# A change to a kernel

A Trainium2 kernel in raw Bass. Each change is traced through the code before it is run; then its result is given, and at the end why.

## The inputs

From the reference program:

~~~python
D_MODEL = 1024
BATCH = 1
SEQ = 256
DEPTH = 1
DEC_BATCH = 1
DEC_SEQ = 64
PAST_LEN = 256
CHUNK = 64
QBLOCK = 128
RMS_EPS = 1e-6
SSM_GROUPS = 32
SSM_GROUP_CH = 16
SSM_WIDTH = SSM_GROUPS * SSM_GROUP_CH
SSM_STATE = 64
DT_MIN = 0.001
DT_MAX = 0.1
MLA_HEADS = 8
QK_NOPE = 64
QK_ROPE = 32
QK_HEAD = QK_NOPE + QK_ROPE
V_HEAD = 64
Q_LORA = 384
KV_LORA = 256
ROPE_BASE = 10000.0
MLA_WIDTH = MLA_HEADS * V_HEAD
MEM_TOKENS = 256
MEM_HEADS = 4
MEM_HEAD = 128
MEM_WIDTH = MEM_HEADS * MEM_HEAD
N_BRANCHES = 3
IN_WIDTH = SSM_WIDTH + Q_LORA + KV_LORA + QK_ROPE + MEM_WIDTH + N_BRANCHES * D_MODEL
N_EXPERT_GROUPS = 4
EXPERTS_PER_GROUP = 8
N_EXPERTS = N_EXPERT_GROUPS * EXPERTS_PER_GROUP
TOP_K_IN_GROUP = 2
EXPERT_FF = 256
kernel_name = "hybrid_s5_mla_memxattn_hiermoe_stream_step"
~~~

The reference program's inputs, by name, type and shape:

~~~text
x_prompt: float32 [1, 256, 1024]
x_sample: float32 [1, 64, 1024]
cache_mla_ckv: float32 [1, 1, 256, 256]
cache_mla_kpe: float32 [1, 1, 256, 32]
cache_ssm_re: float32 [1, 1, 32, 64]
cache_ssm_im: float32 [1, 1, 32, 64]
cache_mem_k: float32 [1, 1, 256, 4, 128]
cache_mem_v: float32 [1, 1, 256, 4, 128]
mem_prompt: float32 [1, 256, 1024]
g_attn: float32 [1, 1024]
w_in: float32 [1, 1024, 4768]
ssm_a_re: float32 [1, 32, 64]
ssm_a_im: float32 [1, 32, 64]
ssm_log_dt: float32 [1, 32]
ssm_b_re: float32 [1, 32, 64, 16]
ssm_b_im: float32 [1, 32, 64, 16]
ssm_c_re: float32 [1, 32, 16, 64]
ssm_c_im: float32 [1, 32, 16, 64]
ssm_d: float32 [1, 512]
w_glu: float32 [1, 512, 2048]
g_qlat: float32 [1, 384]
w_uq: float32 [1, 384, 768]
g_kvlat: float32 [1, 256]
w_ukv: float32 [1, 256, 1024]
g_qn: float32 [1, 96]
g_kn: float32 [1, 96]
w_o_mla: float32 [1, 512, 1024]
g_mem: float32 [1, 1024]
w_mem_kv: float32 [1, 1024, 1024]
g_mqn: float32 [1, 128]
g_mkn: float32 [1, 128]
w_o_mem: float32 [1, 512, 1024]
w_out: float32 [1, 1024, 1024]
g_ffn: float32 [1, 1024]
w_rg: float32 [1, 1024, 4]
b_rg: float32 [1, 4]
w_re: float32 [1, 1024, 32]
b_re: float32 [1, 4, 8]
w_e1: float32 [1, 32, 1024, 256]
w_e3: float32 [1, 32, 1024, 256]
w_e2: float32 [1, 32, 256, 1024]
~~~

## The kernel

This version passes the check below. Parts that the changes do not touch are left out, as marked.

~~~python
import math
from contextlib import ExitStack
import numpy as np
import concourse.bass as bass
from concourse import mybir
F32 = mybir.dt.float32
I32 = mybir.dt.int32
ALU = mybir.AluOpType
ACT = mybir.ActivationFunctionType
AX = mybir.AxisListType
D = 1024
KD = D // 128
SEQ, DEC, PAST, MEMT = 256, 64, 256, 256
TOK = SEQ + DEC
TILES = [(0, 128), (128, 128), (256, 64)]
NT = len(TILES)
# ... lines 17 to 46 left out
    at, out = 0, {}
# ... lines 48 to 120 left out
def attention_order(units):
    last = len(units) - 1
    for n in range(len(units) + 3):
# ... lines 124 to 127 left out
        if n <= last:
            yield "S", n
# ... lines 130 to 136 left out
def middle():
# ... lines 138 to 163 left out
    def attention(kind, units, each):
        for step, m in attention_order(units):
# ... lines 166 to 171 left out
            if step == "S":
# ... lines 173 to 238 left out
TAIL = [("wout", 0, 0), ("wout", 1, 0), ("wout", 2, 0), ("wout", 0, 1), ("yT", 0), ("wout", 1, 1), ("route", 0),
        ("wout", 2, 1), ("wout", 2, 2), ("yT", 1), ("wout", 1, 2), ("route", 1), ("wout", 0, 2), ("yT", 2), ("route", 2)]
# ... lines 241 to 294 left out
    def mark(self, ins, sem=None, by=1):
# ... lines 296 to 302 left out
def build(nc, a, o, scratch):
    ctx = ExitStack()
    with ctx:
# ... lines 306 to 332 left out
        (h2,), _ = place(at4, ("h2", [128, NT, D]))
# ... lines 334 to 340 left out
        (yb, S, Sg, xT), at_routes = place(at5 + size(yT.shape), ("yb", [128, 2, D // 2]), ("S", [128, NT, 128]), ("Sg", [128, NT, 128]),
# ... lines 342 to 363 left out
        (early,), at11 = place(at10, ("early", [128, NEARLY]))
        (trig, wB, wC, rotA, rotB, hS, tab0), at12 = place(
            at11, ("trig", [128, 2, GP, BASE]), ("wB", [128, 2, 4, 128]), ("wC", [128, 2, 4, 128]),
            ("rotA", [128, 2, TOK]), ("rotB", [128, 2, TOK]), ("hS", [128, STATES, 2, TOK]), ("tab0", [128, 2, TOK]))
        tabs = (tab0, tab1)
        (finrow,), _ = place(at11, ("finrow", [GP, 4, 128]))
        (hT, oTmem, oTmla), at13 = place(at12, ("hT", [128, KD, TOK]), ("oTmem", [128, 4, TOK]), ("oTmla", [128, 4, TOK]))
        (gsmall,), _ = place(at12 + size(hT.shape) + size(oTmem.shape), ("gsmall", [128, QL + KVL + 2 * QK + 2 * MD]))
        late = max(at13, at8 + 4 * 16384 + 5 * 8192)
        (uT, gelu, mtmp, mergedT, *W), at14 = place(late, ("uT", [128, 4, TOK]), ("gelu", [128, 2, TOK]), ("mtmp", [128, 2, TOK]),
                                                    ("mergedT", [128, KD, TOK]), *[(f"W{i}", [128, WSLOT]) for i in range(WSLOTS)])
        gsig = gelu
        (crossed0,), crossed_end = place(at4 + size(bbar.shape) + size(btmp.shape), ("crossed0", [128, 2, TOK]))
        (crossed1,), _ = place(late + size(uT.shape) + size(gelu.shape), ("crossed1", [128, 2, TOK]))
        assert crossed_end <= at4 + 10240
        def crossed(t):
            return (crossed0, crossed1)[t // 2][:, t % 2, :]
        (s5raw, dtraw), _ = place(late + 10240, ("s5raw", [GP, 5, 128]), ("dtraw", [GP, 2]))
        E13, E2 = [None] * UPS, [None] * DOWNS
        at = at8
        for kind, n in (("up", 0), ("up", 1), ("down", 0), ("down", 1), ("up", 2), ("up", 3), ("down", 2), ("down", 3), ("down", 4)):
            if kind == "up":
                (E13[n],), at = place(at, (f"E13_{n}", [128, 2, KD, FF]))
            else:
                (E2[n],), at = place(at, (f"E2_{n}", [128, 2, D]))
        (E2[6],), _ = place(at0 + size([128, D]), ("E2_6", [128, 2, D]))
        (E2[5], E13[4], E13[5], E13[6]), at15 = place(late, ("E2_5", [128, 2, D]), *[(f"E13_{n}", [128, 2, KD, FF]) for n in (4, 5, 6)])
        PS = ctx.enter_context(nc.psum_tensor("PS", [128, 8, 512], F32))
        BU, YB = 5, 7
        LAST_RANKS = len(UNITS) % RING
        AB, ROWS, Y = LAST_RANKS, 5, 6
        HT = slice(256, 384)
        SUM = dict(zip(SUMS, [UNIT_NO[key] % RING for key in (LAST_WOUT[NT - 1], ("yT", 2, 0), ("yT", 2, 1), ("route", 2))] + [YB]))
        assert len({AB, ROWS, Y, *SUM.values()}) == 8
        def const(name, rows_=128):
            x, y = CONST[name] if name in CONST else EARLY[name]
            return (cst if name in CONST else early)[0:rows_, x:y]
        ident = const("ident")
        rope = const("rope").rearrange("p (n c d) -> p n c d", n=3, c=2)
        g_ql = gsmall[:, 0:QL]
        g_kv = gsmall[:, QL:QL + KVL]
        o1 = QL + KVL
        g_qn, g_kn = gsmall[:, o1:o1 + QK], gsmall[:, o1 + QK:o1 + 2 * QK]
        g_mq, g_mk = gsmall[:, o1 + 2 * QK:o1 + 2 * QK + MD], gsmall[:, o1 + 2 * QK + MD:]
        names = """x0_loaded x1_loaded x2_loaded x_again gx_loaded params_loaded ident_loaded const_loaded early_loaded warm_ready gains_loaded mem_loaded s5_loaded cache_loaded
            gffn_loaded router_loaded psum_full emptied_act emptied_dve sums_ready rstd_ready h_ready mem_ready
            s5_raw_ready s5_scaled s5_mag_ready s5_reduced s5_sin_ready s5_den s5_rden s5_padded s5_angles s5_trig turn_tables
            bu_full bu_free h_state y_full y_skipped y_square y_inner y_tanh z_ready finals_copied finals_full
            finals_out ql_ready ck_ready qm_ready mk_ready scores_max sums_inverted shares_ready kq_ready gcol_ready gcol_loaded merged h2_ready
# ... lines 413 to 419 stand in the diff
        down_loaded = [sem(f"down_loaded{i}") for i in range(DOWNS)]
        def bank(key):
            return PS[:, UNIT_NO[key] % RING, :]
        def emptied_at(n):
            who = UNITS[n][1]
            return s["emptied_" + who], sum(1 for _, w in UNITS[:n + 1] if w == who)
        def chunk(name, kt, cols):
            return W[SLOT_OF[CHUNK_NO[name]]][:, 0:kt * cols].rearrange("p (k n) -> p k n", k=kt)
        def chunk_view(name):
            _, kt, cols = CHUNKS[CHUNK_NO[name]]
            return chunk(name, kt, cols)
        def chunk_source(name):
            w_in = a["w_in"][0].rearrange("(p k) n -> p k n", k=KD)
            w_mem = a["w_mem_kv"][0].rearrange("(p k) n -> p k n", k=KD)
            dst = chunk_view(name)
            cols = CHUNKS[CHUNK_NO[name]][2]
            first = {"u0": C_U, "u1": C_U + 256, "ql": C_QL, "kv": C_KV, "qm0": C_QM, "qm1": C_QM + 256}
            if name in first:
                return [(dst, w_in[:, :, first[name]:first[name] + cols])]
            if name[:2] in ("mk", "mv"):
                c = (512 if name[1] == "v" else 0) + 256 * int(name[2])
                return [(dst, w_mem[:, :, c:c + cols])]
            if name == "ukv":
                return [(dst, a["w_ukv"][0].rearrange("(k p) n -> p k n", p=128))]
            if name == "uq":
                return [(dst, a["w_uq"][0].rearrange("(k p) n -> p k n", p=128))]
            d0, nd = groups_of(name)[int(name[-1])]
            if name.startswith("gate"):
                c = C_GATE + D * {"A": BRANCH_A, "B": BRANCH_B, "C": BRANCH_C}[name[4]] + 128 * d0
                return [(dst, w_in[:, :, c:c + cols])]
            if name.startswith("out"):
                w = a["w_o_mem"] if name[3] == "C" else a["w_o_mla"]
                return [(dst, w[0].rearrange("(k p) n -> p k n", p=128)[:, :, 128 * d0:128 * d0 + cols])]
            if name.startswith("glu"):
                w = a["w_glu"][0].rearrange("(k p) n -> p k n", p=128)
                n = 128 * nd
                return [(dst[:, :, 0:n], w[:, :, 128 * d0:128 * d0 + n]),
                        (dst[:, :, n:2 * n], w[:, :, D + 128 * d0:D + 128 * d0 + n])]
            w = a["w_out"][0].rearrange("(k p) n -> p k n", p=128)
            return [(dst, w[:, :, 128 * d0:128 * d0 + cols])]
        DMAS_OF = [len(chunk_source(c[0])) for c in CHUNKS]
        def chunk_loaded_at(name):
            n = CHUNK_NO[name]
            return chunk_loaded[SLOT_OF[n]], 16 * sum(DMAS_OF[m] for m in range(n + 1) if SLOT_OF[m] == SLOT_OF[n])
        e13_src = [a["w_e1"][0].rearrange("e (p k) n -> p e k n", k=KD), a["w_e3"][0].rearrange("e (p k) n -> p e k n", k=KD)]
        e2_src = a["w_e2"][0].rearrange("e (p j) n -> p e j n", j=2)
        xp, xs = a["x_prompt"][0], a["x_sample"][0]
        block = ctx.enter_context(nc.Block())
        @block.sync
        def _(sp):
            st = Steps(sp, None)
            stored = []
            def store(dst, src):
                stored.append(st.mark(sp.dma_start(dst, src), s["stored"], 16))
# ... lines 474 to 536 left out
            sp.wait_ge(s["psum_full"], UNIT_NO["mla", "S", len(MLA_UNITS) - 1] + 1)
# ... lines 538 to 544 left out
            def load_up(e):
                for k0, k1 in ((0, KD),) if e < NE - 1 else ((0, LAST_K), (LAST_K, KD)):
                    for n in range(2):
                        sp.dma_start(E13[e % UPS][:, n, k0:k1, :], e13_src[n][:, e, k0:k1, :])                            .then_inc(up_loaded[e % UPS] if k0 == 0 else s["last_up_loaded"], 16)
            def load_down(e):
                for j0, j1 in ((0, 2),) if e < NE - 1 else ((0, 1), (1, 2)):
                    sp.dma_start(E2[e % DOWNS][:, j0:j1, :], e2_src[:, e, j0:j1, :])                        .then_inc(down_loaded[e % DOWNS] if j0 == 0 else s["last_down_loaded"], 16)
# ... lines 552 to 567 left out
            st.after(stored[-1])
# ... lines 569 to 577 left out
            sp.wait_ge(s["merged"], KD)
# ... lines 579 to 589 left out
            for n, (sem_, value) in enumerate(((s["first_gates"], 1), (s["ab_full"], 1))):
# ... lines 591 to 593 left out
            sp.wait_ge(s["seeded"], 1)
# ... lines 595 to 617 left out
            with sp.If(teams > 0):
                sp.wait_ge(s["y_mm"], PAIRS)
                with sp.Fori(0, OV_TEAMS) as i:
                    sp.wait_ge(s["ov_done"], i + 1)
# ... lines 622 to 627 left out
                sp.wait_ge(s["ov_done"], OV_TEAMS + 1)
# ... lines 629 to 635 left out
            st.after(stored[-1])
        @block.tensor
        def _(pe):
            mm = nc.tensor.matmul
# ... lines 640 to 650 left out
            def emptied(key):
                pe.wait_ge(*emptied_at(UNIT_NO[key]))
            def warmed(times):
                for _ in range(times):
                    mm(PS[:, YB, 0:256], wB[:, 0, 0, :], wB[:, 0, 1:3, :], start=True, stop=True)
# ... lines 656 to 667 left out
            def u_part(m, f, n):
                w, out = use("u0"), bank(("u", m))
                for k in range(KD):
                    ins = mm(out[:, f:f + n], w[:, k, 128 * m:128 * m + 128], hT[:, k, f:f + n], start=(k == 0), stop=(k == KD - 1))
                return ins
            def feature_major(key, w, cols, rhs, kt):
                out = begin(key)
                for k in range(kt):
                    ins = mm(out[:, 0:TOK], w[:, k, cols:cols + 128], rhs[:, k, :], start=(k == 0), stop=(k == kt - 1))
                end(ins)
            def token_major(key, w, c0, cols, lhs, f, n, kt, blocks=None):
                out = begin(key)
                for k in range(kt):
                    if blocks is not None:
                        pe.wait_ge(blocks, k + 1)
                    for r, part in column_parts(n, cols):
                        ins = mm(out[r:r + n, 0:part.stop - part.start], lhs[:, k, f:f + n], w[:, k, c0 + part.start:c0 + part.stop],
# ... lines 685 to 695 left out
            emptied(("xT", 0, 0))
            emptied(("xT", 0, 1))
# ... lines 698 to 701 left out
            emptied(("xT", 2, 0))
            emptied(("xT", 2, 1))
# ... lines 704 to 715 left out
            def projection(name, t):
                if (name, t) == ("mk0", 0):
                    emptied(("memT", 1, 1))
# ... lines 719 to 728 left out
            def s5_y(t):
# ... lines 730 to 732 left out
                for c in range(2):
                    for n in range(4):
                        r = 32 * n
                        ins = mm(PS[r:r + 32, YB, 0:TOK], wC[:, c, t, r:r + 32], hS[:, (4 * t + n) % STATES, c, :], start=(c == 0), stop=(c == 1))
                        if c == 1:
                            ins.then_inc(s["y_full"], 1)
            def s5_turn(q):
                t, r = q // 4, 32 * (q % 4)
                if q == 0:
                    emptied(("s5T", 3))
# ... lines 743 to 745 left out
                mm(PS[:, BU, 0:TOK], wB[r:r + 32, 0, t, :], uT[r:r + 32, t, :], start=True, stop=True)
                mm(PS[:, BU + 1, 0:TOK], wB[x:x + 32, 1, t, :], crossed(t)[x:x + 32], start=True, stop=True).then_inc(s["bu_full"], 1)
# ... lines 748 to 765 left out
            def attention(kind, units, step, m):
                    mem_ = kind == "mem"
                    if (step, m) == ("S", 0):
                        emptied(("mkT", 0, 1) if mem_ else ("kqT", len(KQ_UNITS) - 1))
# ... lines 770 to 776 left out
                    if step == "S":
                        for x in range(nh):
                            for c in range(parts):
# ... lines 780 to 785 left out
                                ins = mm(out[n * c:n * c + n, nk * x:nk * x + nk], lhs, rhs, start=True, stop=True)
                        end(ins)
                    elif step == "PT":
# ... lines 789 to 796 left out
                    else:
                        emptied((kind, "PT", m))
                        across_ = 1 if mem_ else 2
                        for i in range(heads // across_):
                            for b, rows_ in enumerate(kb):
                                for r in range(across_):
# ... lines 803 to 810 left out
                                    ins = mm(out[w * r:w * r + w, n * i:n * i + n], values, PT[0:rows_, m % 2, at:at + n],
# ... lines 812 to 830 left out
            def latents_up(m):
                what, j, half = KQ_UNITS[m]
                if m == 0:
                    emptied(("ckT", 4))
# ... lines 835 to 848 left out
            def branch(kind, d):
# ... lines 850 to 854 left out
                else:
                    if d == 0:
                        emptied(("mem", "O", len(MEM_UNITS) - 1) if kind == "outC" else ("mla", "O", len(MLA_UNITS) - 1))
# ... lines 858 to 866 left out
            for kind, *which in MIDDLE:
                if kind in ("mem", "mla"):
                    attention(kind, MEM_UNITS if kind == "mem" else MLA_UNITS, *which)
                elif kind in run:
                    run[kind](*which)
                elif kind.startswith(("gate", "out")):
                    branch(kind, *which)
                elif kind in CHUNK_NO:
                    projection(kind, *which)
                elif kind == "last_y":
                    s5_y(GP // 4 - 1)
            pe.wait_ge(s["z_ready"], 4)
            for g, (d0, nd) in enumerate(DGROUPS):
                for d in range(d0, d0 + nd):
                    w = use(f"glu{g}")
                    feature_major(("glug", d), w, 128 * (nd + d - d0), uT, 4)
                    feature_major(("gluv", d), w, 128 * (d - d0), uT, 4)
            def rows_turned(t):
                n = TILES[t][1]
                emptied(LAST_WOUT[t])
                for g in range(2):
                    out = begin(("yT", t, g))
                    for k in range(4):
                        ins = nc.tensor.transpose(out[:, k * n:k * n + n], X[0:n, t, 4 * g + k::KD], ident[0:n, 0:n])
                    end(ins)
            def route(t):
                n = TILES[t][1]
                emptied(("yT", t, 1))
                if t == 0:
                    pe.wait_ge(s["router_ready"], 1)
                out = begin(("route", t))
                for k in range(KD):
                    ins = mm(out[0:n, 0:NG + NE], yT[:, k, 0:n], wr[:, k, :], start=(k == 0), stop=(k == KD - 1))
                end(ins)
            both = Ek[:, 2]
            def first_ranks():
                pe.wait_ge(s["onehot_ready"], 1)
                pe.wait_ge(s["const_loaded"], 16)
                mm(PS[:, YB, 0:NE], const("upper"), both[:, 0, :], start=True, stop=True).then_inc(s["rank_full"], 1)
            def next_ranks():
                pe.wait_ge(s["onehot_ready"], 2)
                mm(PS[:, YB, NE:2 * NE], const("upper"), both[:, 1, :], start=True, stop=False)
                mm(PS[:, YB, NE:2 * NE], const("ones"), both[:, 0, :], start=False, stop=True).then_inc(s["rank_full"], 1)
            def counted():
                for t in range(NT - 1):
                    mm(PS[:, LAST_RANKS, 0:2 * NE], const("ones"), both[:, t:t + 1, :].broadcast_to([128, 2, NE]), start=(t == 0), stop=False)
            def last_ranks():
                pe.wait_ge(s["onehot_ready"], NT)
                mm(PS[:, LAST_RANKS, 0:NE], const("upper", DEC), both[0:DEC, 2, :], start=False, stop=False)
                mm(PS[:, LAST_RANKS, NE:2 * NE], const("ones", DEC), both[0:DEC, 2, :], start=False, stop=True).then_inc(s["rank_full"], 1)
            def warming(out, cols):
                mm(PS[:, out, 0:cols], ident, h2[:, 0, 0:cols], start=True, stop=True)
            def seed(n):
                t, cs = SUMS[n]
                rows_ = TILES[t][1]
                for c in cs:
                    r = 64 * c if len(cs) > 1 else 0
                    ins = mm(PS[r:r + rows_, SUM[SUMS[n]], :], ident[0:rows_, 0:rows_], X[0:rows_, t, 512 * c:512 * c + 512],
                             start=True, stop=False)
                return ins
# ... lines 927 to 934 stand in the diff
                return range(4 * h, 4 * h + 4)
# ... lines 936 to 941 stand in the diff
            def choose(g, h, ks):
                if ks[0] == 0:
                    pe.wait_ge(s["chosen"], g + NT)
                    pe.wait_ge(s["weights_ready"], g)
                elif ks[0] == 4:
                    pe.wait_ge(s["xt_ready"], 2 * g + 1)
                ins = x_products(ROWS, h, ks, range(NT))
                if ks[-1] % 4 == 3:
                    ins.then_inc(s["xt_full"], 1)
            for kind, *which in TAIL:
                if kind == "wout":
                    g, t = which
                    f, n = TILES[t]
                    token_major((kind, g, t), use(f"wout{g}"), 0, 128 * DGROUPS[g][1], mergedT, f, n, KD,
                                s["merged"] if (kind, g, t) == TAIL[0] else None)
                elif kind == "yT":
                    if which[0] == NT - 1:
                        choose_first(0, 0, (0, 1))
                        next_ranks()
# ... lines 961 to 969 stand in the diff
                choose_first(1, h)
# ... lines 971 to 976 stand in the diff
            pe.wait_ge(s["emptied_act"], sum(1 for _, w in UNITS if w == "act"))
            def weight_transposes(full):
                for t, (f, n) in enumerate(TILES):
                    ins = nc.tensor.transpose(PS[:, ROWS, f:f + n], Sg[0:n, t, :], ident[0:n, 0:n])
                ins.then_inc(full, 1)
            def spread(g):
                pe.wait_ge(s["gated"], g + 1)
                weight_transposes(s["weights_full"])
            def up(p):
                for e in (2 * p, 2 * p + 1):
                    pe.wait_ge(up_loaded[e % UPS], 32 * (e // UPS + 1))
                pe.wait_ge(s["xt_ready"], 2 * (p // 2) + 1)
                for k in range(KD):
                    if k == 4:
                        pe.wait_ge(s["xt_ready"], 2 * (p // 2) + 2)
                    if (p, k) == (PAIRS - 1, LAST_K):
                        pe.wait_ge(s["last_up_loaded"], 32)
                    ins = up_products(k, [(2 * p + n) % UPS for n in range(2)], 64 * (p % 2))
                ins.then_inc(s["ab_full"], 1)
            def first_up():
                for e in range(2):
                    pe.wait_ge(up_loaded[e], 32)
                for m, (full, x_half) in enumerate(((s["first_gates"], True), (s["ab_full"], False))):
                    for k in range(KD):
                        if x_half and k % 4 == 0:
                            pe.wait_ge(s["xt_ready"], k // 4 + 1)
                        ins = up_products(k, range(2), 0, slice(m, m + 1))
                    ins.then_inc(full, 1)
            def up_products(k, slots, place_, which=slice(0, 2)):
                for n, slot in enumerate(slots):
                    for j in range(2):
                        r = 64 * n + B * j
                        ins = mm(PS[r:r + B, AB, 128 * which.start:128 * which.stop], xT[:, k, place_ + B * n:place_ + B * n + B],
                                 E13[slot][:, which, k, j::2], start=(k == 0), stop=(k == KD - 1))
                return ins
            def hid_transpose(p):
                par = p % 2
                pe.wait_ge(s["hid_ready"], p + 1)
                if p > 0:
                    pe.wait_ge(s["ht_ready"], p)
                nc.tensor.transpose(PS[:, AB, HT], hid[:, par, :], ident).then_inc(s["ht_full"], 1)
            def down(p):
                for e in (2 * p, 2 * p + 1):
                    pe.wait_ge(down_loaded[e % DOWNS], 16 * (e // DOWNS + 1))
                pe.wait_ge(s["ht_ready"], p + 1)
                if p > 0:
                    pe.wait_ge(s["y_dve"], p)
                    pe.wait_ge(s["y_act"], p)
                second = (s["last_down_loaded"], 16) if p == PAIRS - 1 else None
                down_products([(2 * p + n) % DOWNS for n in range(2)], p % 2, second).then_inc(s["y_mm"], 1)
            def down_products(slots, par, second=None):
                for j in range(2):
                    if j == 1 and second is not None:
                        pe.wait_ge(*second)
                    for c in range(2):
                        for n, slot in enumerate(slots):
                            r = 64 * c + B * n
                            ins = mm(PS[r:r + B, Y, :], hidT[:, par, 64 * n + B * j:64 * n + B * j + B],
                                     E2[slot][:, j, 512 * c:512 * c + 512], start=(j == 0), stop=(j == 1))
                return ins
            def sum_products(n, first, last):
                t, cs = SUMS[n]
                f, rows_ = TILES[t]
                for c in cs:
                    r = 64 * c if len(cs) > 1 else 0
                    ins = mm(PS[r:r + rows_, SUM[SUMS[n]], :], WG[:, f:f + rows_], yb[:, c, :], start=first, stop=last)
                return ins
            def add_team(g, ns):
                for n in ns:
                    if n == 0:
                        pe.wait_ge(s["weights_ready"], g + 1)
                        pe.wait_ge(s["y_dve"], 2 * g + 2)
                        pe.wait_ge(s["y_act"], 2 * g + 2)
                    sum_products(n, False, g == TEAMS - 1).then_inc(s["sum_full"], 1)
            for p in range(PAIRS):
                if p == PAIRS - 1:
                    pe.wait_ge(s["ov_ready"], 2)
                    teams = pe.value_load(ovi[0:1, OV_TEAMS * TEAM:], min_val=0, max_val=OV_TEAMS)
                    pe.wait_ge(s["weights_ready"], TEAMS)
                    for _ in range(2):
# ... lines 1057 to 1063 stand in the diff
                    seed(1)
                    seed(2)
                if p > 0 and p % 2 == 0:
                    add_team(p // 2 - 1, range(3))
                elif p % 2 == 1 and p < PAIRS - 1:
                    choose(p // 2 + 1, 0, (0, 1))
                hid_transpose(p)
                if p > 0 and p % 2 == 0:
                    add_team(p // 2 - 1, range(3, len(SUMS)))
                elif p % 2 == 1 and p < PAIRS - 1:
# ... lines 1074 to 1081 stand in the diff
            add_team(TEAMS - 1, range(len(SUMS)))
            with pe.If(teams > 0):
                with pe.Fori(0, OV_TEAMS) as i:
                    pe.wait_ge(s["ov_chosen"], NT * i + NT)
                    pe.sem_inc(s["pe_passed"], 1)
                    for h in range(2):
                        x_products(ROWS + h, h, x_half(h), range(NT)).then_inc(s["ov_xt_full"], 1)
                    pe.wait_ge(s["ov_gated"], i + 1)
                    pe.wait_ge(s["ov_xt_ready"], 2 * i + 2)
                    weight_transposes(s["ov_weights_full"])
                    pe.wait_ge(s["ov_w"], 16 * 3 * TEAM * i + 16 * 3 * TEAM)
                    for h in range(2):
                        for k in range(KD):
                            ins = up_products(k, [2 * h, 2 * h + 1], 64 * h)
                        ins.then_inc(s["ov_ab"], 1)
                        pe.wait_ge(s["ov_hid"], 2 * i + h + 1)
                        nc.tensor.transpose(PS[:, AB, HT], hid[:, h, :], ident).then_inc(s["ov_ht_full"], 1)
                        pe.wait_ge(s["ov_ht_ready"], 2 * i + h + 1)
                        if h > 0:
                            pe.wait_ge(s["ov_y_dve"], 2 * i + h)
                        down_products([2 * h, 2 * h + 1], h).then_inc(s["ov_y_mm"], 1)
                    pe.wait_ge(s["ov_weights_ready"], i + 1)
                    pe.wait_ge(s["ov_y_dve"], 2 * i + 2)
                    for n in range(len(SUMS)):
                        sum_products(n, True, True).then_inc(s["ov_sum_full"], 1)
        @block.scalar
        def _(act):
            st = Steps(act, s["act_step"])
            fn = nc.scalar.activation
            junk_at = [None] * 4
            def full(key):
                act.wait_ge(s["psum_full"], UNIT_NO[key] + 1)
                return bank(key)
            def empty(dst, src, func=ACT.Copy, **kw):
                return st.mark(fn(dst, src, func, **kw), s["emptied_act"])
            def empty_rows(dst, src, n):
                parts = column_parts(n, dst.free_size())
                return [st.mark(fn(dst[:, part], src[r:r + n, 0:part.stop - part.start], ACT.Copy),
                                s["emptied_act"] if part.stop == dst.free_size() else None) for r, part in parts]
            def sumsq(key, srcs, *after, head=0, ready="sums_ready"):
                n = norm_rows(key)
                st.after(*after)
                for h, src in enumerate(srcs):
                    w = src.free_size()
                    parts = [h % 4] if w <= 256 else [0, 1, 2, 3]
                    for m in {junk_at[q] for q in parts if junk_at[q]}:
                        st.after(m)
                    q = parts[0]
                    ins = fn(junk[0:n, 256 * q:256 * q + w], src, ACT.Square, accum_out=sums[0:n, NORM_NO[key], head + h:head + h + 1])
# ... lines 1131 to 1168 left out
            def projection(name, t):
# ... lines 1170 to 1179 left out
                elif what == "kv":
# ... lines 1181 to 1199 left out
            def attention(kind, units, step, m):
# ... lines 1201 to 1218 left out
                if step == "S":
                    src = full((kind, "S", m))
# ... lines 1221 to 1227 left out
                elif step == "PT":
# ... lines 1229 to 1235 left out
            def query_latents(t):
                f, n = TILES[t]
                if t == 0:
                    act.wait_ge(s["stored"], 16 * 10)
# ... lines 1240 to 1285 left out
            for kind, *which in MIDDLE:
                if kind[0:3] in ("mem", "mla"):
                    attention(kind[0:3], MEM_UNITS if kind[0:3] == "mem" else MLA_UNITS, *which)
                elif kind in run:
                    run[kind](*which)
                elif kind.startswith("gate"):
                    if (kind, which[0]) == ("gateA", 0):
                        act.wait_ge(s["stored"], 16 * 10)
                    dst = {"A": gateA, "B": gateB, "C": mergedT}[kind[-1]]
                    empty(dst[:, which[0], :], full((kind, which[0]))[:, 0:TOK], ACT.Tanh, scale=0.5)
                elif kind in CHUNK_NO:
                    projection(kind, *which)
# ... lines 1298 to 1302 left out
            for t, (f, n) in enumerate(TILES):
                if t == NT - 1:
                    act.wait_ge(*emptied_at(UNIT_NO["wout", 1, t]))
                    sumsq(("f", t), [X[0:n, t, LAST_COLS:D]], head=1, ready="rest_summed")
# ... lines 1307 to 1345 left out
            for p in range(PAIRS):
# ... lines 1347 to 1349 left out
                elif p < PAIRS - 1:
# ... lines 1351 to 1369 left out
        def _(dve):
            st = Steps(dve, s["dve_step"])
# ... lines 1372 to 1375 left out
            def link(ins, sem_=None):
                st.after(st.mark(ins, sem_))
# ... lines 1378 to 1435 left out
            def normalised(kind, t):
# ... lines 1437 to 1439 left out
                elif kind == "ck":
                    c = ckv[0:n, KEY_OF_TILE[t], 0:KVL]
                    scaled_rows(c, c, norm(("ck", t)), g_kv[0:n], s["ck_ready"])
                elif kind == "qm":
# ... lines 1444 to 1460 left out
            def turn_scan(q, c):
                if c == 0:
                    st.after(rotated[q])
                for f, n, initial in ((0, SEQ, 0.0), (SEQ, DEC, s5par[:, 2 + c, q:q + 1])):
                    mag = s5tmp[:, 2, q:q + 1].broadcast_to([128, n])
                    scanned[q] = st.mark(V_.tensor_tensor_scan(rotB[:, c, f:f + n], mag, rotA[:, c, f:f + n], initial, ALU.mult, ALU.add))
            def turn_back(q):
# ... lines 1468 to 1481 left out
                st.mark(V_.tensor_copy(finals[:, :, :, q].rearrange("p s c -> p c s"), dst[:, :, SEQ - 1:TOK:DEC]), s["finals_copied"])
# ... lines 1483 to 1489 left out
            def attention(kind, units, step, m):
# ... lines 1491 to 1493 left out
                if step == "R":
                    dve.wait_ge(*emptied_at(UNIT_NO[kind, "S", m]))
                    V_.reciprocal(w[:, 2, 0:nh], w[:, 1, 0:nh]).then_inc(s["sums_inverted"], 1)
                if step == "S":
                    t, n = units[m][1], 128
                    nk = sum(key_blocks(units[m]))
                    src = full((kind, "S", m))[:, 0:nh * nk]
# ... lines 1501 to 1515 left out
            def key_positions():
                dve.wait_ge(s["cache_loaded"], 16 * 8)
                st.after((s["ck_ready"], NT))
                for j0, n, rows_, where in ((0, 2, 128, slice(0, 2)), (2, 2, 128, slice(0, 2)), (4, 1, DEC, slice(2, 3))):
# ... lines 1520 to 1560 left out
            for kind, *which in MIDDLE:
                if kind[0:3] in ("mem", "mla"):
                    attention(kind[0:3], MEM_UNITS if kind[0:3] == "mem" else MLA_UNITS, *which)
                elif kind == "norm_kq":
                    heads_up(*which)
                elif kind.startswith("norm_"):
                    normalised(kind[5:], *which)
                elif kind == "z1":
                    gelu_inner(*which)
                elif kind == "z3":
                    gelu_outer(*which)
                elif kind == "last_y":
                    y_skip(3)
                elif kind == "turn_in":
                    turn_in(*which)
                elif kind == "turn_scan":
                    turn_scan(*which)
                elif kind == "turn_back":
                    turn_back(*which)
                elif kind.startswith("out"):
                    gated(kind, *which)
            for d in range(KD):
# ... lines 1583 to 1589 left out
                V_.scalar_tensor_tensor(mergedT[:, d, :], m, 0.5, mergedT[:, d, :], ALU.mult, ALU.add).then_inc(s["merged"], 1)
# ... lines 1591 to 1605 left out
            def normed(t, ks=slice(0, KD)):
                n = TILES[t][1]
                src, gain = (x.rearrange("p (q k) -> p k q", k=KD)[:, ks, :] for x in (X[0:n, t, :], grow[0:n, :]))
                scaled_rows(h2[0:n, t, :].rearrange("p (k q) -> p k q", k=KD)[:, ks, :], src, norm(("f", t)), gain, s["h2_ready"])
            def logits(t):
                n = TILES[t][1]
                src, r = full(("route", t)), norm(("f", t))
# ... lines 1613 to 1662 left out
            def first_places(t, x):
                return V_.tensor_scalar(S[:, t, :], const("iota"), x[:, 0, t], None, ALU.is_equal)
            def all_places(t, x):
                return V_.scalar_tensor_tensor(S[:, t, :], const("iota"), x[:, 1, t], S[:, t, :], ALU.is_equal, ALU.add)
# ... lines 1667 to 1740 left out
            def overflow_teams():
# ... lines 1742 to 1752 left out
                dve.sem_inc(s["ov_done"], 1)
            def hidden(p):
                dve.wait_ge(s["tanh_ready"], p + 1)
                hidden_products(p % 2, s["dve_moe"], p, s["hid_ready"])
# ... lines 1757 to 1785 left out
            for p in range(PAIRS):
# ... lines 1787 to 1793 left out
                elif p == 3:
# ... lines 1795 to 1799 left out
            with dve.If(teams > 0):
                dve.wait_ge(s["rows_out_dve"], 3)
                dve.wait_ge(s["rows_out_act"], 3)
                with dve.Fori(0, OV_TEAMS) as i:
                    dve.wait_ge(s["ov_done"], i + 1)
                    x = rid_ov[:, :, :, None]
                    for t in range(NT):
                        first_places(t, x).then_inc(s["ov_step"], 1)
                    dve.wait_ge(s["ov_step"], OV_STEPS * i + 3)
                    for t in range(NT):
                        all_places(t, x).then_inc(s["ov_chosen"], 1)
                    for k in range(2):
                        for t in range(NT):
                            gated_places(k, t, x).then_inc(s["ov_step"], 1)
                    dve.wait_ge(s["ov_step"], OV_STEPS * i + 9)
                    all_gated().then_inc(s["ov_gated"], 1)
                    V_.tensor_scalar(rid_ov[:], rid_ov[:], 128.0, None, ALU.subtract).then_inc(s["ov_step"], 1)
                    for h in range(2):
                        dve.wait_ge(s["ov_tanh"], 2 * i + h + 1)
                        hidden_products(h, s["ov_half"], 2 * i + h, s["ov_hid"])
# ... lines 1820 to 1822 left out
                        V_.tensor_copy(yb[64 * h:64 * h + 64, 0, :], PS[0:64, Y, :]).then_inc(s["ov_step"], 1)
                        V_.tensor_copy(yb[64 * h:64 * h + 64, 1, :], PS[64:128, Y, :]).then_inc(s["ov_y_dve"], 1)
                    dve.wait_ge(s["ov_step"], OV_STEPS * i + OV_STEPS)
                    dve.wait_ge(s["ov_y_dve"], 2 * i + 2)
                    for n, (t, cs) in enumerate(SUMS):
                        dve.wait_ge(s["ov_sum_full"], len(SUMS) * i + n + 1)
                        rows_ = TILES[t][1]
                        for c in cs:
                            r = 64 * c if len(cs) > 1 else 0
                            x = X[0:rows_, t, 512 * c:512 * c + 512]
                            V_.tensor_tensor(x, x, PS[r:r + rows_, SUM[t, cs], :], ALU.add).then_inc(s["ov_added"], 1)
                    dve.wait_ge(s["ov_added"], (len(SUMS) + 1) * i + len(SUMS) + 1)
                    dve.sem_inc(s["ov_done"], 1)
        @block.gpsimd
        def _(pool):
            st = Steps(pool, s["pool_step"])
            g_ = nc.gpsimd
            def link(ins, sem_=None):
                st.after(st.mark(ins, sem_))
            def norms(first, last):
                for n in range(first, last):
# ... lines 1844 to 1846 left out
                    if key == ("f", NT - 1):
                        pool.wait_ge(s["rest_summed"], 1)
                        more = means[0:rows_, n, 1:2]
                        link(g_.tensor_scalar(more, sums[0:rows_, n, 1:2], 1.0 / D, EPS, ALU.mult, ALU.add))
                    pool.wait_ge(s["sums_ready"], n + 1)
                    link(g_.tensor_scalar(means[0:rows_, n, 0:heads], sums[0:rows_, n, 0:heads], 1.0 / NORM_WIDTH[key[0]], more, ALU.mult, ALU.add))
                    g_.tensor_tensor(rstd[0:rows_, n, 0:heads], means[0:rows_, n, 0:heads], halves[0:rows_, 0:heads], ALU.pow)\
                        .then_inc(s["rstd_ready"], 1)
            link(g_.memset(halves[:], -0.5))
# ... lines 1856 to 1859 left out
            tt, ts = g_.tensor_tensor, g_.tensor_scalar
# ... lines 1861 to 1882 left out
            pool.wait_ge(s["s5_mag_ready"], 1)
            link(tt(tmp[14], tmp[2], tmp[7], ALU.mult))
            link(tt(tmp[15], tmp[2], tmp[5], ALU.mult))
            link(ts(tmp[16], tmp[14], -1.0, None, ALU.add))
            pool.wait_ge(s["s5_rden"], 1)
            for out, x, y, op in ((12, are, aim, ALU.add), (13, None, None, ALU.subtract)):
                if out == 12:
                    link(tt(tmp[17], tmp[16], are, ALU.mult))
                    link(tt(tmp[18], tmp[15], aim, ALU.mult))
                else:
                    link(tt(tmp[17], tmp[15], are, ALU.mult))
                    link(tt(tmp[18], tmp[16], aim, ALU.mult))
                link(tt(tmp[17], tmp[17], tmp[18], op))
                link(tt(tmp[out], tmp[17], tmp[11], ALU.mult))
            pool.wait_ge(s["early_loaded"], 16)
            pool.wait_ge(s["psum_full"], UNIT_NO["xT", NT - 1, 1] + 1)
            pool.wait_ge(s["params_loaded"], 16 * 7)
            fre, fim = (x[:, :, None].broadcast_to([128, GP, CH]) for x in (tmp[12], tmp[13]))
            br, bi = braw[:, 0], braw[:, 1]
            for c, (p0, p1, op) in enumerate((((fre, br), (fim, bi), ALU.subtract), ((fre, bi), (fim, br), ALU.add))):
                st.mark(tt(btmp[:, 2 * c], p0[0], p0[1], ALU.mult))
                link(tt(btmp[:, 2 * c + 1], p1[0], p1[1], ALU.mult))
                link(tt(bbar[:, c], btmp[:, 2 * c], btmp[:, 2 * c + 1], op))
                st.mark(ts(bpad[:, c, :, 0, :], bbar[:, c], const("sel_b")[:, 0:1], None, ALU.mult))
                st.mark(ts(bpad[:, c, :, 1, :], bbar[:, c], const("sel_b")[:, 1:2], None, ALU.mult), s["s5_padded"])
            for c in range(2):
                st.mark(ts(cpad[:, c, :, 0, :], craw[:, c], const("sel_c")[:, 2 * c:2 * c + 1], None, ALU.mult))
                st.mark(ts(cpad[:, c, :, 1, :], craw[:, c], const("sel_c")[:, 2 * c + 1:2 * c + 2], None, ALU.mult), s["s5_padded"])
            def turn_tables(q):
                T = tabs[q % 2]
                if q >= 2:
                    pool.wait_ge(s["h_state"], q - 1)
                link(g_.tensor_copy(T[:, :, 0:BASE], trig[:, :, q, :]))
                n = BASE
                while n < SEQ:
                    t1, t2 = turnt[:, 0, :, 0:n], turnt[:, 1, :, 0:n]
                    cn, sn = (T[:, c:c + 1, n - 1:n].broadcast_to([128, 2, n]) for c in range(2))
                    st.mark(tt(t1, T[:, :, 0:n], cn, ALU.mult))
                    link(tt(t2, T[:, :, 0:n], sn, ALU.mult))
                    st.mark(tt(T[:, 0, n:2 * n], t1[:, 0], t2[:, 1], ALU.subtract))
                    link(tt(T[:, 1, n:2 * n], t1[:, 1], t2[:, 0], ALU.add))
                    n *= 2
                g_.tensor_copy(T[:, :, SEQ:TOK], T[:, :, 0:DEC]).then_inc(s["turn_tables"], 1)
            pool.wait_ge(s["s5_trig"], 1)
            for q in range(2):
                turn_tables(q)
            for kind, *which in MIDDLE:
                if kind == "turn_in" and 1 <= which[0] < GP - 1:
                    turn_tables(which[0] + 1)
# ... lines 1932 to 1937 stand in the diff
         "ssm_c_re", "ssm_c_im", "ssm_d", "w_glu", "g_qlat", "w_uq", "g_kvlat", "w_ukv", "g_qn", "g_kn", "w_o_mla",
         "g_mem", "w_mem_kv", "g_mqn", "g_mkn", "w_o_mem", "w_out", "g_ffn", "w_rg", "b_rg", "w_re", "b_re", "w_e1",
         "w_e3", "w_e2"]
OUTPUTS = [("y_p", (SEQ, D), (1, SEQ, D)), ("y_s", (DEC, D), (1, DEC, D)),
           ("ckv_p", (SEQ, KVL), (1, 1, SEQ, KVL)), ("kpe_p", (SEQ, ROPE), (1, 1, SEQ, ROPE)),
           ("sre_p", (GP, 128), (1, 1, G, ST)), ("sim_p", (GP, 128), (1, 1, G, ST)),
           ("mem_k", (MEMT, MH * MD), (1, 1, MEMT, MH, MD)), ("mem_v", (MEMT, MH * MD), (1, 1, MEMT, MH, MD)),
           ("ckv_s", (DEC, KVL), (1, 1, DEC, KVL)), ("kpe_s", (DEC, ROPE), (1, 1, DEC, ROPE)),
           ("sre_s", (GP, 128), (1, 1, G, ST)), ("sim_s", (GP, 128), (1, 1, G, ST))]
def kernel(**inputs):
    import concourse.bacc as bacc
    from concourse.bass_utils import run_bass_kernel_spmd
    nc = bacc.Bacc("TRN2", target_bir_lowering=False, num_devices=1)
    arrays = {f"in_{name}": np.ascontiguousarray(inputs[name]) for name in NAMES}
    arrays["in_consts"] = constants()
    a = {name[3:]: nc.dram_tensor(name, x.shape, mybir.dt.from_np(x.dtype), kind="ExternalInput").ap() for name, x in arrays.items()}
    o = {name: nc.dram_tensor(f"out_{name}", shape, F32, kind="ExternalOutput").ap() for name, shape, _ in OUTPUTS}
    scratch = {"h2": nc.dram_tensor("h2_rows", (TOK, D), F32, kind="Internal").ap(),
               "y": nc.dram_tensor("expert_rows", (NBLK * B, D), F32, kind="Internal").ap()}
    build(nc, a, o, scratch)
    r = run_bass_kernel_spmd(nc, [arrays], core_ids=[0])
    return tuple(np.asarray(r.results[0][f"out_{name}"]).reshape(shape) for name, _, shape in OUTPUTS)
~~~

## The check

Each version is built for the chip and then run in the instruction-level simulator with its race detector on. The run must end, and the outputs must be finite and agree with the reference within bounds. A version can fail by a data race, a semaphore race, a deadlock, NaN or inf, wrong values, a read of memory that it has not written, or a refusal by the build. The simulator fills memory that was never written with NaN and refuses most reads of bytes that still belong to an earlier tile.

## Change 1, to the kernel above

~~~diff
--- before.py
+++ after.py
@@ -413,7 +413,7 @@
             router_ready logits_in logits_exp onehot_ready rank_full chosen ov_ready gated weights_full weights_ready xt_full xt_ready
             ab_full tanh_ready hid_ready ht_full ht_ready y_mm y_dve y_act sum_full seeded rows_out_dve rows_out_act
             ov_w ov_chosen ov_gated ov_weights_full ov_weights_ready ov_xt_full ov_xt_ready ov_ab ov_tanh ov_hid ov_ht_full ov_ht_ready ov_y_mm ov_y_dve ov_sum_full
-            ov_added ov_step ov_done stored pe_passed act_step dve_step pool_step dve_moe ov_half last_up_loaded last_down_loaded first_gates rest_summed""".split()
+            ov_added ov_step ov_done stored pe_passed act_step dve_step pool_step dve_moe ov_half last_up_loaded last_down_loaded first_gates rest_summed h2_padded""".split()
         s = {n: sem(n) for n in names}
         chunk_loaded = [sem(f"chunk_loaded{i}") for i in range(WSLOTS)]
         up_loaded = [sem(f"up_loaded{i}") for i in range(UPS)]
@@ -927,8 +927,7 @@
             def x_products(bank_, h, ks, ts):
                 for k in ks:
                     for t in ts:
-                        n = TILES[t][1]
-                        ins = mm(PS[:, bank_, 128 * (k % 4):128 * (k % 4) + 128], h2[0:n, t, 128 * k:128 * k + 128], S[0:n, t, :],
+                        ins = mm(PS[:, bank_, 128 * (k % 4):128 * (k % 4) + 128], h2[:, t, 128 * k:128 * k + 128], S[:, t, :],
                                  start=((k, t) == (4 * h, 0)), stop=((k, t) == (4 * h + 3, NT - 1)))
                 return ins
             def x_half(h):
@@ -936,6 +935,8 @@
             def choose_first(t, h, ks=None):
                 pe.wait_ge(s["chosen"], t + 1)
                 pe.wait_ge(s["h2_ready"], t + 1 + (h if t == NT - 1 else 0))
+                if t == NT - 1:
+                    pe.wait_ge(s["h2_padded"], 1)
                 ins = x_products(ROWS + h, h, ks or x_half(h), (t,))
                 if t == NT - 1:
                     ins.then_inc(s["xt_full"], 1)
@@ -961,9 +962,10 @@
                     rows_turned(*which)
                     if which[0] == 1:
                         first_ranks()
+                    elif which[0] == NT - 1:
+                        choose_first(0, 0, (2, 3))
                 else:
                     route(*which)
-            choose_first(0, 0, (2, 3))
             choose_first(0, 1)
             counted()
             for h in range(2):
@@ -971,6 +973,8 @@
             last_ranks()
             emptied(LAST_WOUT[NT - 1])
             seed(0)
+            emptied(("route", NT - 1))
+            seed(3)
             for h in range(2):
                 choose_first(2, h)
             pe.wait_ge(s["emptied_dve"], sum(1 for _, w in UNITS if w == "dve"))
@@ -1057,7 +1061,7 @@
                         warming(ROWS, 512)
                 if p == 0:
                     first_up()
-                    seed(3)
+                    seed(4).then_inc(s["seeded"], 1)
                 else:
                     up(p)
                 if p == 2:
@@ -1074,8 +1078,6 @@
                     choose(p // 2 + 1, 0, (2, 3))
                 if p % 2 == 0:
                     spread(p // 2)
-                if p == 0:
-                    seed(4).then_inc(s["seeded"], 1)
                 down(p)
                 if p % 2 == 1 and p < PAIRS - 1:
                     choose(p // 2 + 1, 1, x_half(1))
@@ -1932,6 +1934,8 @@
                 elif kind in ("qm1", "mk1", "ql", "kv", "kq"):
                     n = NORM_NO[{"qm1": "qm", "mk1": "mk", "kv": "ck"}.get(kind, kind), which[0]]
                     norms(n, n + 1)
+            pool.wait_ge(s["merged"], KD)
+            link(g_.memset(h2[DEC:128, NT - 1, :], 0.0), s["h2_padded"])
             norms(NORM_NO["f", 0], len(NORMS))
 NAMES = ["x_prompt", "x_sample", "cache_mla_ckv", "cache_mla_kpe", "cache_ssm_re", "cache_ssm_im", "cache_mem_k",
          "cache_mem_v", "mem_prompt", "g_attn", "w_in", "ssm_a_re", "ssm_a_im", "ssm_log_dt", "ssm_b_re", "ssm_b_im",
~~~

### Trace

1. The hunks in order.
   - Names: adds semaphore `h2_padded`.
   - `x_products`: operands become `h2[:, t, ...]` and `S[:, t, :]`, 128 rows, also for tile 2 (64 tokens).
   - `choose_first`: for `t == NT - 1`, a wait on `h2_padded` ≥ 1.
   - TAIL loop: `choose_first(0, 0, (2, 3))` moves between `rows_turned(2)` and `route(2)`; bank ROWS = 5.
   - After `seed(0)`: `emptied(("route", NT - 1))`, then `seed(3)`.
   - p = 0: `seed(3)` leaves; `seed(4)` with `seeded` comes directly after `first_up()`, earlier than `hid_transpose(0)` and `spread(0)`.
   - Pool: waits for `merged` ≥ KD, then memsets `h2[64:128, 2, :]` and signals `h2_padded`.

2. New semaphore: one increment, from `link(g_.memset(...), s["h2_padded"])`. `link` is `st.after(st.mark(ins, sem_))`, so Pool also waits for its own memset. PE waits for the value 1. One producer, no clear printed: no ambiguity. The call has the form used elsewhere with `s["s5_padded"]`.

3. Who writes the new h2 rows? `normed(2)` writes `h2[0:n, t, :]` with n = 64, so rows 64 to 127 of tile 2 come only from the memset. Its columns are the full 1024, which covers k = 0..7 in `128 * k:128 * k + 128`. PE first reads these rows in `choose_first(2, 0)`, behind the new wait. `choose(...)` and the overflow loop come later on PE. Warming reads `h2[:, 0, ...]`, tile 0. The operand is SBUF on Pool, which is legal; the Trainium skill's GPSIMD page says Pool lacks PSUM access only.

4. Does the memset hit live bytes? h2 sits at `at4`, 3*1024*4 = 12288 bytes; the memset covers bytes 8192..12287 there. `crossed0` also lies there. With GP = 16 and CH = 16, and taking bbar as two and btmp as four [16, 16] planes, they are 2048 and 4096 bytes; crossed0 is 2*320*4 = 2560 and ends at 8704. So its last 512 bytes overlap tile 2, used by `crossed(1)`. Its reader is `mm(PS[x...], wB[...], crossed(t)[x:x + 32])` in the MIDDLE loop. `merged` reaches 8 only after DVE consumes the glu products, which PE issues after MIDDLE; the TensorE page says matmuls complete in program order. Those reads are finished. Another occupant of bytes 10240 onward is hinted at by `assert crossed_end <= at4 + 10240`; its placement is left out, and no printed line shows it alive after `merged`.

5. Can Pool's new wait close a cycle? `merged` is incremented by DVE's `scalar_tensor_tensor(mergedT...)`, before any `wout` is finished. The Pool work delayed is `norms(NORM_NO["f", 0], ...)`, which waits for sums of X. X is complete only after wout, and wout waits for `merged`. Nothing printed before the eighth `merged` needs those norms. The wait is met earlier than the work it delays.

6. Are rows 64..127 of S, tile 2, written and finite? `first_places` writes `S[:, t, :]` and `all_places` writes `S[:, t, :]`, all 128 partitions, for every t. The values are comparisons with iota, 0 or 1, plus S. So S is finite. `last_ranks` also writes `PS[:, LAST_RANKS, ...]` on all rows. Could an unused row match a place? Possibly, giving S = 1, but its h2 is 0.0 and the product adds 0. The lines calling these helpers for the first teams are left out; the overflow calls show them used for `range(NT)`. Weights use `Sg[0:n, t, :]`, unchanged.

7. Moved `choose_first(0, 0, (2, 3))`. Its waits are `chosen` ≥ 1 and `h2_ready` ≥ 1, both already met by `choose_first(0, 0, (0, 1))`, issued before `next_ranks()` in the same branch. So no new blocking. Bank 5: the first call has start at (k, t) = (0, 0), clearing the bits of the bank; k = 2, 3 go to columns 256..511, bits clear, so they overwrite. Between them come next_ranks (bank 7) and rows_turned(2).

8. Which banks are those? The assert needs {AB, 5, 6, SUM...} to be eight. With RING 5 and the units in TAIL order, the last four units are wout(0,2), yT(2,0), yT(2,1), route(2), in banks 1, 2, 3, 4, and AB = 0. wout(1,2) and route(1) held banks 4 and 0. Neither rows_turned(2) nor route(2) touches bank 5. The group stays whole, and the later groups t = 1, 2 for h = 0 still accumulate without start.

9. `seed(3)`: `SUM` zips the fourth SUMS entry with `("route", 2)`, bank 4. Is the reader of route(2) finished? `emptied(("route", NT - 1))` waits for the evacuation count through the last unit. Could that count need something PE has not yet issued? `last_ranks()` just before waits for `onehot_ready` ≥ 3, which follows the tile 2 logits, and all earlier units have been issued. So it is reachable without `choose_first(2, h)`. No later unit uses bank 4; `choose_first` uses 5 and 6, ranks 7 and 0.
   X read by seed(3) is complete: `rows_turned(t)` waited for `LAST_WOUT[t]` for every tile and has read whole rows.

10. `seed(4)` on YB = 7. It overwrites ranks of tiles 0 and 1, from `first_ranks` and `next_ranks`. The old place followed the `hid_ready` and `gated` waits; does the new one lose an order? PE has waited for `chosen` ≥ 3 in `choose_first(2, 0)`. S depends on those ranks, so the DVE reads that feed the places are finished. `gated_places(k, t, x)` is passed positions x, as in the overflow form. The main rank reader is left out; nothing printed reads bank 7 after `chosen`. The neighbouring `first_up` uses bank 0.

11. `seeded` lets SP go on. `E2_6` is placed at `at0 + size([128, D])`; whether that is X tiles 1 and 2 depends on an omitted placement of X. If it is, every seed on those tiles must precede the signal. Formerly seeds 0, 3, 4 preceded it and seeds 1, 2 came at p = 2. Now again 0, 3, 4 precede it, and PE completes in order. Other X readers: `normed` feeds `h2_ready` ≥ 4, waited for by PE in `choose_first(2, 1)`, which in turn follows the sums through `rstd_ready`. The earlier signal therefore still covers them.

12. Seed accumulation: seed has start=True; `sum_products(n, False, ...)` comes at p = 2 and later. Bank 3 and bank 7 receive no other start after the moved seeds: `weight_transposes` and `warming` target bank 5, `hid_transpose` bank 0, down bank 6. `weights` waits stay in `add_team`. The partial sums survive.

13. Weighing: no printed line is violated. The riskiest new access is the Pool memset of aliased h2 rows, closed for crossed0 by `pool.wait_ge(s["merged"], KD)` and for the PE reads by `pe.wait_ge(s["h2_padded"], 1)`. Second is seed(4) on the rank bank without the `gated` wait, closed by `chosen` ≥ 3. The remaining doubt is in omitted lines: other tenants near at4 + 10240, and late rank readers. The forecast is that the check is passed.

Verdict before the run: it passes the check (chance of passing: 77 in 100).

### Result

The version passed the check. It also gave the right result on a Trainium2 chip.

## Why change 1 passed

A near version failed with a data race:

~~~text
RaceCondition: Serialization hazard (Pool instruction with Q7 core 0 writing SBUF partitions 64-79 then Pool instruction with Q7 core 4 writing SBUF partitions 64-79): the earlier instruction is Pool instruction #337 and engine Pool is only synchronized with Pool instructions through #336 when the current instruction issues; two Q7 cores both reading, or both writing, the same 16 SBUF partitions at the same time can corrupt data and hang the Pool engine (seen on trn2 hardware). Make the Pool engine wait for the earlier instruction's completion before it issues the current one.
Earlier instruction:
[cut]
~~~

From that version to this one:

~~~diff
--- before.py
+++ after.py
@@ -963,7 +963,8 @@
                     if which[0] == 1:
                         first_ranks()
+                    elif which[0] == NT - 1:
+                        choose_first(0, 0, (2, 3))
                 else:
                     route(*which)
-            choose_first(0, 0, (2, 3))
             choose_first(0, 1)
             counted()
@@ -973,4 +974,6 @@
             emptied(LAST_WOUT[NT - 1])
             seed(0)
+            emptied(("route", NT - 1))
+            seed(3)
             for h in range(2):
                 choose_first(2, h)
@@ -1059,5 +1062,5 @@
                 if p == 0:
                     first_up()
-                    seed(3)
+                    seed(4).then_inc(s["seeded"], 1)
                 else:
                     up(p)
@@ -1076,6 +1079,4 @@
                 if p % 2 == 0:
                     spread(p // 2)
-                if p == 0:
-                    seed(4).then_inc(s["seeded"], 1)
                 down(p)
                 if p % 2 == 1 and p < PAIRS - 1:
@@ -1935,5 +1936,5 @@
                     norms(n, n + 1)
             pool.wait_ge(s["merged"], KD)
-            g_.memset(h2[DEC:128, NT - 1, :], 0.0).then_inc(s["h2_padded"], 1)
+            link(g_.memset(h2[DEC:128, NT - 1, :], 0.0), s["h2_padded"])
             norms(NORM_NO["f", 0], len(NORMS))
 NAMES = ["x_prompt", "x_sample", "cache_mla_ckv", "cache_mla_kpe", "cache_ssm_re", "cache_ssm_im", "cache_mem_k",
~~~

The weak point was the new Pool write, `g_.memset(h2[DEC:128, NT - 1, :], 0.0)`. It starts at partition 64, and a Pool instruction's Q7 cores are counted from its operand's start, so core 0 writes partitions 64-79. Next comes `norms(NORM_NO["f", 0], len(NORMS))`. Its first `tensor_scalar` writes `means[0:rows_, ...]` from partition 0, with 128 rows for tile 0, so there core 4 writes 64-79.

The rule, from the message, is that two Q7 cores must not both read or both write the same 16 partitions at once. The GPSIMD page adds that consecutive Pool instructions are no barrier between cores. The wait on `sums_ready` concerns ScalarE's sums and does not order the memset.

`link(..., s["h2_padded"])` makes Pool wait for its own memset first. The near version had only `.then_inc(s["h2_padded"], 1)`, which informs PE but does not hold Pool. The message, core 0 then core 4 on 64-79, fits that pair; its cut text does not name the instructions, so memset then `tensor_scalar` is likely.

The other differing lines, which move `choose_first`, `seed(3)` and `seed(4)`, are PE work and cannot cause a Pool-to-Pool hazard.

The trace in hindsight. Step 2 holds the deciding fact, "so Pool also waits for its own memset", but treats it as a semaphore count; the core overlap is never raised. Step 13 therefore ranks the wrong closing lines, `merged` and `h2_padded` on PE.

Step 2 is false in "the form used elsewhere with `s["s5_padded"]`": those printed calls are `st.mark(..., s["s5_padded"])`, and no other printed Pool `link` call passes a semaphore.

Step 12 is false as written in "Bank 3 and bank 7 receive no other start after the moved seeds": `seed(3)` is in bank 4, and the overflow loop's `sum_products(n, True, True)` starts every `SUM` bank, 4 and 7 included. It does no harm, because PE issues that loop after `add_team(TEAMS - 1, ...)` and it waits for `ov_chosen`, which DVE gives only after its `rows_out_dve` and `rows_out_act` waits. Step 10's "nothing printed reads bank 7 after `chosen`" is too wide for the same reason: DVE's overflow add reads `PS[r:r + rows_, SUM[t, cs], :]`, which is bank 7 for the fifth entry, though as a sum and not as ranks.

The recounted sums hold: 6144 + 2560 = 8704, 512 bytes of overlap, banks 1 to 4 and 0.

Step 2's wait rests on the left-out `Steps` body, steps 4 and 11 on unseen placements, step 6 on unseen callers, step 8 on an unprinted RING, step 10 on an unseen rank reader. The pass settles these doubts for the checker; the chip run was also right.

To carry over. When a Pool instruction is added whose operand starts at another partition than its Pool neighbour's, map the Q7 cores from each start partition and find the Pool-side wait between the two; a signal to another engine is not that wait.
